# A change to a kernel

A Trainium2 kernel in raw Bass. Each change is traced through the code before it is run; then its result is given, and at the end why.

## The inputs

From the reference program:

~~~python
D_MODEL = 1024
BATCH = 1
SEQ = 512
DEPTH = 2
HEAD_DIM = 64
N_HEADS = 16
DIL_WINDOWS = (128, 512, 2048)
DIL_RATES = (1, 4, 16)
N_DIL = 3
N_KV_HEADS = 2
CMP_STRIDE = 16
CMP_LEN = 32
CMP_HIDDEN = 128
SEL_BLOCK = 64
N_SELECT = 16
SLIDE_WINDOW = 512
D_FF = 2816
Q_BLOCK = 128
ROPE_THETA = 10000.0
EPS = 1e-6
DEPTH_2 = 1
D_MIX = D_MODEL
D_LRU = D_MIX // 2
D_CONV = D_MIX - D_LRU
LRU_HEADS = 8
LRU_HEAD_DIM = D_LRU // LRU_HEADS
LRU_CONV_WIDTH = 4
LRU_C = 8.0
LRU_A_MIN = 0.9
LRU_A_MAX = 0.999
CONV_GROUPS = 8
CONV_GROUP_DIM = D_CONV // CONV_GROUPS
CONF_KERNEL = 31
PEER_HEADS = 8
PEER_N_KEYS = 128
PEER_N_EXPERTS = PEER_N_KEYS ** 2
PEER_D_QUERY = 256
PEER_HALF = PEER_D_QUERY // 2
PEER_TOPK = 16
PEER_BLOCK = 128
_drawn_inputs = setup_inputs
def setup_inputs(seed=0):
    out = dict(first_inputs(seed))
    for name, value in second_inputs(seed + 1).items():
        if name != "x":
            out[name + "_2"] = value
    return out
def setup_inputs(seed=0):
    import zlib
    import numpy as np
    out = dict(_drawn_inputs(seed))
    spreads = {}
    factors = {'a_q_gain': 6.881,
     'a_k_gain': 7.149,
     'kv_norm_g': 4.644,
     'kv_k_gain': 8.0,
     'b_q_gain': 8.0,
     'lru_b_rg_2': 36.591,
     'lru_b_ig_2': 7.661,
     'conf_norm_g_2': 13.964,
     'conf_norm_b_2': 15.289,
     'beta_lru_2': 17.473,
     'beta_conv_2': 18.682,
     'ffn_norm_g_2': 15.642,
     'final_norm_g_2': 8.694,
     'mix_norm_g_2': 2.744}
    for name, (base, spread) in spreads.items():
        noise = np.random.default_rng([zlib.crc32(name.encode()), seed]).standard_normal(out[name].shape)
        drawn = base * np.exp(spread * noise) if base else spread * noise
        out[name] = __import__('jax').numpy.asarray(drawn.astype(out[name].dtype))
    for name, factor in factors.items():
        out[name] = (out[name] * factor).astype(out[name].dtype)
    return out
~~~

## The kernel

This version passes the check below. Parts that the changes do not touch are left out, as marked.

~~~python
import concourse.bass as bass
import numpy as np
from concourse import mybir
from contextlib import ExitStack
F32 = mybir.dt.float32
F32R = mybir.dt.float32r
BF16 = mybir.dt.bfloat16
U32 = mybir.dt.uint32
ALU = mybir.AluOpType
ACT = mybir.ActivationFunctionType
AX = mybir.AxisListType
P = 128
T = 512
D = 1024
# ... lines 15 to 22 left out
NB = T // P
# ... lines 24 to 39 left out
def scratch(k, ctx, name, shape, dt=F32):
    k.made += 1
    return ctx.enter_context(k.nc.sbuf_tensor(f"{name}_{k.made}", shape, dt))
def signals(k, ctx, prefix, names):
    made = {n: ctx.enter_context(k.nc.semaphore(prefix + n)) for n in names}
    ctx.callback(lambda: [k.nc.gpsimd.sem_clear(sem) for sem in made.values()])
    return made
def two_step(eng, count, body, start=0):
    pairs = count // 2
    if pairs > 1:
        with eng.Fori(0, pairs) as i:
            body(i, start)
            body(i, start + 1)
    else:
        for c in range(start, start + 2 * pairs):
            body(0, c)
    if count % 2:
        body(0, start + count - 1)
# ... lines 58 to 63 left out
def split_hi(k, i, c):
    if isinstance(i, int) and i * 2 + c >= N_SLABS:
        return
    k.nc.scalar.wait_ge(k.raw_in[c % 2], 16 * (i + c // 2 + 1))
    k.nc.scalar.wait_ge(k.slab_used, 2 * i + c + 1)
    k.nc.scalar.activation(k.whi[:, c % 2, :], k.raw[:, c % 2, :], ACT.Copy).then_inc(k.hi_in, 1)
def split_lo(k, i, c):
    if isinstance(i, int) and i * 2 + c >= N_SLABS:
        return
    nc = k.nc
    nc.vector.wait_ge(k.hi_in, 2 * i + c + 1)
    nc.vector.tensor_tensor(k.wlo[:, c % 2, :], k.raw[:, c % 2, :], k.whi[:, c % 2, :].bitcast(F32),
                            ALU.subtract).then_inc(k.raw_free, 1)
# ... lines 77 to 79 left out
    mm = k.nc.tensor.matmul
    hi, lo = k.whi[:, slot, col:col + m], k.wlo[:, slot, col:col + m]
    mm(out, hi, rhs_hi, start=start, stop=False)
    mm(out, hi, rhs_lo, start=False, stop=False)
    return mm(out, lo, rhs_hi, start=False, stop=stop)
def mm3_moving(k, out, x_hi, x_lo, slot, col, n, start, stop):
    mm = k.nc.tensor.matmul
    hi, lo = k.whi[:, slot, col:col + n], k.wlo[:, slot, col:col + n]
    mm(out, x_hi, hi, start=start, stop=False)
    mm(out, x_hi, lo, start=False, stop=False)
    return mm(out, x_lo, hi, start=False, stop=stop)
# ... lines 91 to 93 left out
class Ada:
    def __init__(self, k, ctx, base, ring=ADA_RING):
# ... lines 96 to 116 left out
        k, ve = self.k, self.k.nc.vector
# ... lines 118 to 122 left out
        k, ve = self.k, self.k.nc.vector
        ve.wait_ge(self.s["used"], 16 * i + 8 * half + 8 + self.ring)
        at = bass.ds(16 * i + 8 * (half + self.base), KT)
# ... lines 126 to 128 left out
    def gains(self, groups):
        k, ve = self.k, self.k.nc.vector
        ve.wait_ge(self.s["read"], groups)
        for g in range(self.base, self.base + groups):
            m = k.mod[:, 8 * g:8 * g + 8]
            if g in (9, 10):
                if g == 10:
                    ins = ve.scalar_tensor_tensor(k.gain[:, 48:56], m, 1.0, col(k, "kv_g", 0, 8), ALU.add, ALU.mult)
# ... lines 137 to 140 left out
            if kind == 1:
                ins = ve.scalar_tensor_tensor(k.gain[:, at:at + 8], m, 1.0, col(k, "norm_g", at, 8), ALU.add, ALU.mult)
# ... lines 143 to 148 left out
        par_in, const, ones = signals(k, ctx, "init_", ("par_in", "const", "ones")).values()
        ada = Ada(k, ctx, 0, 2 * KT)
        ring = scratch(k, ctx, "norm_ring", [P, 2, T])
        blk = ctx.enter_context(nc.Block(no_gpsimd_drain=True))
        @blk.sync
        def _(sp):
            sp.dma_start(k.h[:], d["x"]).then_inc(const, 16)
            sp.dma_start(k.cols[:], d["cols"]).then_inc(par_in, 16)
            sp.dma_start(k.ident[:], d["ident"]).then_inc(const, 16)
            sp.wait_ge(const, 32)
            sp.sem_inc(k.n["h"], KT)
            sp.wait_ge(k.init_in[11], 16)
            load_slab(k, sp, 0, 0)
            load_slab(k, sp, 0, 1)
        @blk.gpsimd
        def _(gp):
            ada.load_c(gp, d)
            for m in range(2 * KT):
                ada.load(gp, d, 0, m)
        @blk.scalar
        def _(act):
            ada.silu_c(act)
            for t in range(KT):
                norm_square(k, act, t, t, ring)
            norm_warm(k, act)
            norm_std(k, act)
            split_hi(k, 0, 0)
        @blk.tensor
        def _(pe):
            pe.sem_inc(k.slab_used, 2)
            pe.wait_ge(ones, 1)
            for t in range(KT):
                norm_sum(k, pe, t, ring)
# ... lines 182 to 217 left out
    for _ in range(count):
        k.nc.tensor.matmul(bank(k, b), x, w, start=True, stop=True)
# ... lines 220 to 225 left out
        last = k.nc.tensor.matmul(bank(k, SUM_BANK, 1, b), total[:, b * P:(b + 1) * P], k.ones[:, 0:1],
                                  start=b == 0, stop=b == NB - 1)
# ... lines 228 to 234 left out
        last = k.nc.tensor.matmul(bank(k, SUM_BANK, 1, b), ring[:, n % 2, b * P:(b + 1) * P], k.ones[:, 0:1],
                                  start=n == 0 and b == 0, stop=n == KT - 1 and b == NB - 1)
# ... lines 237 to 247 left out
    V = k.nc.vector
# ... lines 249 to 253 left out
        last = k.nc.tensor.matmul(bank(k, rb, P, b * P), k.r4[:, 1, b:b + 1].to_broadcast([P, P]), k.ident[:],
                                  start=True, stop=True)
    last.then_inc(k.n["r"], 1)
def norm_high(k, act, stage, shift, between=None):
    for t in range(KT):
        act.wait_ge(k.n["scaled"], KT * k.heads + t + 1)
        k.nc.scalar.activation(k.xh[:, t, :], stage[:, t % 2, :], ACT.Identity,
                               bias=0.0 if shift is None else shift[:, t:t + 1]).then_inc(k.n["hi"], 1)
        if t == 2 and between:
            between()
def norm_low(k, ve, stage, gain, shift, rb, permuted=False, between=None):
    V = k.nc.vector
    ve.wait_ge(k.n["r"], k.heads + 1)
    def scaled(t):
        if t > 1:
            ve.wait_ge(k.n["lo"], KT * k.heads + t - 1)
        src, r, dst = k.h[:, t, :], bank(k, rb), stage[:, t % 2, :]
        if permuted:
            src = src.rearrange("p (m r) -> p r m", r=4)
            r = r.rearrange("p (m r) -> p r m", r=4)
            dst = dst.rearrange("p (r m) -> p r m", r=4)
# ... lines 275 to 286 left out
def mm3_tile(k, pe, t, outs, slot, cols):
    mm = k.nc.tensor.matmul
# ... lines 289 to 294 left out
        last = mm(out, k.whi[:, slot, c:c + P], k.xl[:, t, :], start=False, stop=t == KT - 1)
    return last
def mm3_tile_moving(k, pe, t, outs, slot, c, n):
    mm = k.nc.tensor.matmul
# ... lines 299 to 305 left out
        last = mm(out, k.xl[:, t, r * P:(r + 1) * P], k.whi[:, slot, c:c + n], start=False, stop=t == KT - 1)
    return last
def stage_ffn(k, name, norm, gate, d=None, ada_base=None):
# ... lines 309 to 313 left out
    with ExitStack() as ctx:
        hh = scratch(k, ctx, "hid_hi", [P, FT, T], F32R)
        hl = scratch(k, ctx, "hid_lo", [P, FT, T], F32R)
        sil = scratch(k, ctx, "silu", [P, 2, T], F32)
        ada = None
# ... lines 319 to 326 stand in the diff
                for c in range(6):
                    body(3 * i, c, i)
# ... lines 329 to 331 left out
        def _(sp):
            two_step(sp, n_in + n_out, lambda i, c: load_slab(k, sp, i, c), f + 2)
        if ada:
            @blk.gpsimd
            def _(gp):
                ada.load_c(gp, d)
# ... lines 338 to 343 stand in the diff
                act.wait_ge(k.slab_used, 2 * i + f + c + 3)
                act.wait_ge(hid_lo, 2 * i + c + 1)
                nc.scalar.activation(sil[:, c % 2, :], bank(k, c % 2), ACT.Silu).then_inc(silu_ready, 1)
                act.wait_ge(prod_ready, 2 * i + c + 3)
# ... lines 348 to 452 left out
def bank(k, b, n=T, at=0):
    return k.ps[:, b * T + at:b * T + at + n]
# ... lines 455 to 462 left out
def stage_project_dilated(k, d, hf, norm, qkT, vt, vw, mask):
    nc = k.nc
    f = FIRST["qkv"] + 18 * hf
    with ExitStack() as ctx:
        def sb(name, shape, dt=F32):
            return scratch(k, ctx, name, shape, dt)
        sq, a, b = (sb("dp_" + n, [P, T]) for n in ("sq", "a", "b"))
# ... lines 470 to 472 left out
        rinv = sb("dp_rinv", [P, 8])
# ... lines 474 to 476 left out
        blk = ctx.enter_context(nc.Block(no_gpsimd_drain=True))
# ... lines 478 to 483 left out
        def _(sp):
            sp.dma_start(rope[:], d["rope_perm"]).then_inc(s["const"], 16)
            sp.dma_start(gains[:], d["gains"][:, 0:6, :]).then_inc(s["const"], 16)
            if hf == 0:
                sp.dma_start(k.h_dram, k.h[:].rearrange("p k t -> p (k t)")).then_inc(s["kept"], 16)
                sp.dma_start(mask[:], d["mask_dil"]).then_inc(s["kept"], 16)
            two_step(sp, 18, lambda i, c: load_slab(k, sp, i, c), f + 2)
            if hf == 0:
                sp.wait_ge(s["kept"], 32)
        @blk.gpsimd
        def _(gp):
            gp.wait_ge(s["freed"], 16)
            gp.dma_start(k.v_dram.rearrange("r m n -> m r n"), vt[:, 0, :, :]).then_inc(k.v_in, 16)
            gp.wait_ge(k.v_in, 208 * hf + 16)
            for n, (first, _, _) in enumerate(WINDOWS):
                for r in range(NB):
                    gp.dma_start(vw[HD * (r % 2):HD * (r % 2) + HD, n, r // 2, :], k.v_dram[r, first:first + 64, :]).then_inc(k.v_in, 16)
            gp.wait_ge(k.v_in, 208 * hf + 208)
        @blk.tensor
        def _(pe):
            pe.sem_inc(s["tr"], 4)
# ... lines 505 to 619 left out
        def sb(name, shape, dt=F32):
            return scratch(k, ctx, name, shape, dt)
# ... lines 622 to 627 left out
        blk = ctx.enter_context(nc.Block(no_gpsimd_drain=True))
# ... lines 629 to 637 left out
        def _(sp):
            if hf == 1:
                for a, x in ((0, k.xh), (1, k.xl)):
                    sp.dma_start(x[:, 0:4, :].rearrange("p k t -> p (k t)").bitcast(F32),
                                 k.h[:, 4 * a:4 * a + 4, :].rearrange("p k t -> p (k t)")).then_inc(s["back"], 16)
                sp.wait_ge(s["back"], 32)
# ... lines 644 to 784 left out
        blk = ctx.enter_context(nc.Block(no_gpsimd_drain=True))
        o = k.h[:].rearrange("p k t -> p (k t)").rearrange("p (r n) -> p r n", r=NB)
        @blk.sync
        def _(sp):
            if attention:
                sp.wait_ge(s["tr"], KT)
            if attention or saved:
                sp.dma_start(k.h[:].rearrange("p k t -> p (k t)"), k.h_dram).then_inc(s["h_back"], 16)
            for c in range(4):
                load_slab(k, sp, 0, f + 2 + c)
# ... lines 795 to 897 left out
        def sb(name, shape, dt=F32):
            return scratch(k, ctx, name, shape, dt)
# ... lines 900 to 905 left out
        sq, t, a, b, rot = (sb("kv_" + n, [P, NB, 2, HD]) for n in ("sq", "t", "a", "b", "rot"))
        st = sb("kv_st", [P, 2, 8])
# ... lines 908 to 911 left out
        blk = ctx.enter_context(nc.Block(no_gpsimd_drain=True))
# ... lines 913 to 1070 left out
        def sb(name, shape, dt=F32):
            return scratch(k, ctx, name, shape, dt)
        sq, a, b = (sb("nq_" + n, [P, T]) for n in ("sq", "a", "b"))
# ... lines 1074 to 1083 left out
        blk = ctx.enter_context(nc.Block(no_gpsimd_drain=True))
# ... lines 1085 to 1111 left out
        def _(gp):
            nc.gpsimd.memset(kcp[:], 0.0).then_inc(s["zero"], 1)
            nc.gpsimd.memset(vcb[:], 0.0).then_inc(s["zero"], 1)
            nc.gpsimd.memset(vz[:, 0:16 * P].rearrange("p (n a d) -> p n a d", a=2, d=HD)[:, :, 0, :], 0.0).then_inc(s["zero"], 1)
            nc.gpsimd.memset(vz[:, 16 * P:16 * P + HD], 0.0).then_inc(s["zero"], 1)
            gp.wait_ge(s["trc"], 8)
            for h in range(1, 4):
                own, _ = own_rows(h)
                nc.gpsimd.tensor_copy(qs[own, h, :, :], qT[own, :, h // 2, :]).then_inc(s["qhi"], 1)
            gp.wait_ge(s["qhi"], 3)
# ... lines 1122 to 1261 left out
def stage_attend_nsa(k, d, qT, gates, rs, kk, kc, vz, vcb, qs, causal, mcmp):
    nc = k.nc
    NC, G, PAIRS = 32, 2 * NH, NH // 2
    with ExitStack() as ctx:
        def sb(name, shape, dt=F32):
            return scratch(k, ctx, name, shape, dt)
# ... lines 1268 to 1277 left out
        blk = ctx.enter_context(nc.Block(no_gpsimd_drain=True))
# ... lines 1279 to 1299 left out
        def _(gp):
            for h in range(4, NH):
                own, _, src = queries(h)
                gp.wait_ge(s["s"], item(4 * ((h - 4) // 2) + 2 + h % 2, 3) + 1)
                gp.wait_ge(s["s"], item_c((h - 4) // 2) + 1)
                nc.gpsimd.tensor_copy(qs[own, h % 4, :, :], src).then_inc(s["qhi"], 1)
# ... lines 1306 to 1581 left out
    V = k.nc.vector
# ... lines 1583 to 1591 left out
    V = k.nc.vector
    n = [0]
    def step(ins):
        n[0] += 1
        ins.then_inc(mx["lam"], 1)
        ve.wait_ge(mx["lam"], n[0])
    ve.wait_ge(mx["ex"], 2)
    e, q, q2, acc, m = (ls[:, j, :] for j in (1, 2, 3, 4, 5))
# ... lines 1600 to 1611 left out
    V = k.nc.vector
# ... lines 1613 to 1615 left out
    for n, (tap, to, at, size) in enumerate(((0, 2, 0, T - 2), (1, 1, 0, T - 1), (3, 0, 1, T - 1))):
# ... lines 1617 to 1626 left out
        blk = ctx.enter_context(nc.Block(no_gpsimd_drain=True))
        @blk.sync
        def _(sp):
            two_step(sp, 8, lambda i, c: load_slab(k, sp, i, c), f + 2)
            for dst, name in consts:
                sp.dma_start(dst[:], d[name]).then_inc(mx["const"], 16)
# ... lines 1633 to 1651 left out
            def step(i, c):
                if c > 0:
                    split_hi(k, i, f + c + 1)
                act.wait_ge(k.slab_used, 2 * i + f + c + 3)
                nc.scalar.activation(z[:, bass.ds(4 * i + 2 * c, 2), :],
                                     bank(k, 2 * (c % 2), 2 * T).rearrange("p (a t) -> p a t", a=2), ACT.Copy)\
                    .then_inc(s["read"], 1)
# ... lines 1659 to 1719 left out
def stage_branches(k, z, y, glu, acc, diag, xc, wgt, gones, rows, sel, ls, mx):
    nc = k.nc
    with ExitStack() as ctx:
# ... lines 1723 to 1735 left out
        blk = ctx.enter_context(nc.Block(no_gpsimd_drain=True))
# ... lines 1737 to 1861 left out
        def _(ve):
# ... lines 1863 to 1948 left out
            scaled(3)
# ... lines 1950 to 1970 stand in the diff
    return 2 + 3 * (j // 2) + j % 2 if j < 14 else 8 + j
def peer_order(pq, u):
# ... lines 1973 to 1975 left out
    return made + list(u[14:])
# ... lines 1977 to 1983 stand in the diff
            return lambda name, shape, dt=F32: scratch(k, stack, name, shape, dt)
        sb = into(ctx)
        sel = sb("peer_sel", [P, NB, 3, P])
        ge_flat = sb("px_act", [P, 4 * TD])
# ... lines 1988 to 1997 stand in the diff
            keys = sb("pr_keys", [P, 16, P])
            qt = sb("pr_qt", [P, 2, 2, T])
            sc, sc2 = sb("pr_s", [P, 2, 2, NB, P]), sb("pr_s2", [P, 2, NB, P])
            v, ix, ixf = sb("pr_v", [P, NB, 2, 16]), sb("pr_ix", [P, NB, 2, 16], U32), sb("pr_ixf", [P, NB, 2, 16], BF16)
            cand, cand2 = sb("pr_c", [P, NB, PAIRS]), sb("pr_c2", [P, NB, PAIRS])
            top, pos = sb("pr_top", [P, NB, 16]), sb("pr_pos", [P, NB, 16], U32)
            part_u, part_f = sb("pr_pu", [P, 4, NB, 16], U32), sb("pr_pf", [P, 4, NB, 16], BF16)
# ... lines 2005 to 2044 stand in the diff
            if between:
                between()
# ... lines 2047 to 2052 left out
        def store_act(sp, j):
            sp.wait_ge(s["ug"], 2 * j + 2 + 4)
            sp.dma_start(k.act_dram[j], ge[:, j % 2].rearrange("p c t -> p (c t)")).then_inc(s["act_out"], 16)
# ... lines 2056 to 2074 stand in the diff
                j = keys_at.get(m - 3)
# ... lines 2076 to 2089 stand in the diff
            sp.dma_start(gain[:], d["fin_g"]).then_inc(s["gain"], 16)
            for n, r in enumerate(ORDER):
                sp.wait_ge(s["o"], n + 1)
                sp.dma_start(out[r * P:(r + 1) * P, :], ot[:, n % 2, :]).then_inc(s[f"out{n % 2}"], 16)
# ... lines 2094 to 2096 left out
        def _(gp):
            asked = [0]
            def load_act(j):
                gp.wait_ge(s["act_free"], j + 1 + 2)
                if j >= 2:
                    gp.wait_ge(s["prod"], 2 * j - 2)
                gp.dma_start(ai[:, j % 2].rearrange("p c t -> p (c t)"), k.act_dram[j]).then_inc(a_in[j % 2], 16)
# ... lines 2104 to 2130 stand in the diff
                    load_act(j + 3)
                if j % 2 == 0 and j // 2 + 2 < N_U // 2:
# ... lines 2133 to 2155 left out
        def keys_of(pe, h, j, i, n, between=None):
            slab_ready(k, i, n)
            for half in range(2):
                pe.wait_ge(s["ug"], 4 * h + 2 * j + half + 1)
                for kt in range(KT):
                    last = mm3(k, bank(k, 2 * (j % 2) + half, TD), n % 2, kt * 256 + half * P, k.xh[:, kt, 0:TD],
                               k.xl[:, kt, 0:TD], kt == 0, kt == KT - 1)
# ... lines 2163 to 2176 stand in the diff
            slot = (f + AT_V + j) % 2
            for r in ((2, 0, 1) if first else range(NBD)):
                if first and r < 2:
                    pe.wait_ge(s["ug"], 2 * (N_U - 2 + r) + 2 + 4)
                tok = slice(r * P, (r + 1) * P)
                for dh in range(2):
                    for half in range(2):
                        at = half * D + dh * T
                        hi, lo = gh[:, j % 2, half, tok], gl[:, j % 2, half, tok]
# ... lines 2186 to 2191 left out
            if not final:
                last.then_inc(k.slab_used, 1)
# ... lines 2194 to 2203 stand in the diff
                keys_of(pe, 2 * i, 2 * c, 3 * i, f + 2 + 3 * c)
                scores(pe, i, c + 1)
                keys_of(pe, 2 * i, 2 * c + 1, 3 * i, f + 3 + 3 * c)
            two_step(pe, 7, head)
            for j in PLAIN:
                keys_of(pe, 0, j, 0, f + 8 + j)
                if j == PLAIN[0]:
                    pe.wait_ge(s["qc"], HEADS)
# ... lines 2212 to 2238 stand in the diff
            two_step(pe, N_U - TAIL_AT - 2, lambda i, c: keys_of(pe, i, c, i, f + 8 + c), TAIL_AT + 2)
            pe.wait_ge(s["htc"], 2 * NBD)
# ... lines 2241 to 2244 left out
        def _(act):
# ... lines 2246 to 2256 left out
            def gelu(h, j, i, n, half):
                if half == 0:
                    act.wait_ge(s["u"], 2 * h + j + 1)
                    act.wait_ge(s["act_free"], 2 * h + j + 1)
                else:
                    act.wait_ge(k.slab_used, 2 * i + n + 3)
                A(ge[:, j % 2, half, :], bank(k, 2 * (j % 2) + half, TD), ACT.Gelu_apprx_tanh).then_inc(s["ug"], 1)
# ... lines 2264 to 2283 stand in the diff
                    if half == 0 and not (isinstance(h, int) and 2 * h + j < 2):
                        act.wait_ge(k.slab_used, 2 * h + f + AT_V + j + 1)
# ... lines 2286 to 2292 stand in the diff
                split_hi(k, 3 * i, n + 1)
                query_copy(3 * i, c + 1, n)
# ... lines 2295 to 2301 left out
            for j in PLAIN:
                split_hi(k, 0, f + 8 + j + 1)
                if j == PLAIN[1]:
                    act.wait_ge(s["ht3"], 1)
# ... lines 2306 to 2349 stand in the diff
            his(0, 0)
            gelus(0, 63, 0, f + 8 + 63)
            def gelu_rows(at, n):
                act.wait_ge(s["row_used"], at + n)
                A(wts[:, at:at + n], dots[:, at:at + n], ACT.Gelu_apprx_tanh).then_inc(s["gelu"], 1)
            gelu_rows(0, P)
            def value_step(h, j):
                split_hi(k, h, f + AT_V + j + 1)
                his(h, j + 1)
# ... lines 2359 to 2366 left out
        def _(ve):
            V = nc.vector
            made = [0]
            def link(i, c, ins):
                made[0] += 1
                ins.then_inc(s["ch"], 1)
                ve.wait_ge(s["ch"], STEPS * (2 * i + c + 2) + made[0])
# ... lines 2374 to 2423 left out
            def names_and_gates(i, c):
# ... lines 2425 to 2433 left out
                for j in range(2):
                    which = part_f[:, j].rearrange("p r n -> p (r n)").unsqueeze(2).to_broadcast([P, NB * 16, 16])
# ... lines 2436 to 2439 left out
                    link(i, c, V.tensor_reduce(sel[:, :, j, bass.ds(32 * i + 16 * c, 16)], pr[:], AX.X, ALU.add))
# ... lines 2441 to 2478 stand in the diff
                V.scalar_tensor_tensor(acc, row_of(n), wts[:, bass.ds(turns * ROWS * i + n - P, 1)], acc,
                                       ALU.mult, ALU.add).then_inc(s["row_used"], 1)
            def weigh(at, n, count):
                ve.wait_ge(s["gelu"], count)
                V.tensor_tensor(wts[:, at:at + n], wts[:, at:at + n], sel[:, NBD, 2, at:at + n], ALU.mult).then_inc(s["w"], 1)
            def lows(h, j):
                for half in range(2):
                    V.wait_ge(s["hi"], 4 * h + 2 * j + half + 1)
                    V.tensor_tensor(gl[:, j % 2, half, :], pd[:, half, :], gh[:, j % 2, half, :].bitcast(F32),
# ... lines 2488 to 2494 stand in the diff
            def head(i, c):
# ... lines 2496 to 2504 left out
            split_lo(k, 0, f + 8 + PLAIN[0] + 1)
# ... lines 2506 to 2540 stand in the diff
                split_lo(k, 2 * i, f + AT_V + c + 1)
                if (c + 1) % 2 == 0:
                    V.wait_ge(g_in[((c + 1) // 2) % 2], 16 * i + 16 * ((c + 1) // 4) + 16)
# ... lines 2544 to 2556 left out
            ve.wait_ge(s["acc"], 1)
            for c in range(1, 5):
                value_step(0, c, 0, at, 0, value_ops(c))
# ... lines 2560 to 2566 stand in the diff
                at += value_ops(c)
# ... lines 2568 to 2572 left out
                    V.tensor_tensor(h_tok[:, r, :], h_tok[:, r, :], acc, ALU.add).then_inc(s["sum"], 1)
                    return
                ve.wait_ge(s["y"], r + 1)
                V.tensor_tensor(h_tok[:, r, :], h_tok[:, r, :], k.ps[:, 2 * r * T:2 * (r + 1) * T], ALU.add).then_inc(s["sum"], 1)
# ... lines 2577 to 2579 left out
                V.tensor_scalar(fin[:, 1, r:r + 1], fin[:, 0, r:r + 1], 1.0 / D, EPS, ALU.mult, ALU.add).then_inc(s["mean"], 1)
# ... lines 2581 to 2594 left out
def constants(np):
# ... lines 2596 to 2603 left out
    dist = 4 * (m[:, None, None, None] - key) + (r4[:, None] - r4[None, :])[None, :, :, None]
# ... lines 2605 to 2610 left out
    return dict(
        rope_perm=rope.reshape(P, 4, 2, HD), rope_nat=rope.reshape(NB, P, 2, HD).transpose(1, 0, 2, 3),
# ... lines 2613 to 2619 stand in the diff
    )
# ... lines 2621 to 2645 left out
def build(nc, d, out):
# ... lines 2647 to 2649 left out
    with ExitStack() as ctx:
        def sb(name, shape, dt=F32):
            return ctx.enter_context(nc.sbuf_tensor(name, shape, dt))
        k.cols = sb("cols", [P, N_COLS])
        k.mod = sb("mod", [P, COLS["b_ada"]])
        k.gain = sb("gain", [P, 56])
        k.gate = sb("gate", [P, 48])
        k.ident = sb("ident", [P, P])
# ... lines 2658 to 2681 left out
        k.kv_dram = {n: nc.dram_tensor(f"{n}_dram", shape, F32).ap() for n, shape in (
# ... lines 2683 to 2689 stand in the diff
            return k.gate[:, 24 * l + 8 * s:24 * l + 8 * s + 8]
# ... lines 2691 to 2704 left out
def layouts(np, x, c, norm_g, w_ada, b_ada, ffn_w_in, ffn_w_out, a_w_qkv, a_q_gain, a_k_gain, a_w_o, kv_norm_g,
# ... lines 2706 to 2719 left out
    def put(name, a, at=0):
# ... lines 2721 to 2739 left out
    ada = [np.asarray(w, f).T.reshape(-1, P, D)
# ... lines 2741 to 2748 left out
    a = dict(
        x=np.asarray(x, f)[0].T.reshape(KT, P, T).transpose(1, 0, 2),
        cols=np.concatenate([cols[n] for n in COLS], 1),
        ident=np.eye(P, dtype=f), c_rows=np.broadcast_to(np.asarray(c, f), (P, D)), w_ada=np.concatenate(ada, 0), slabs=slabs,
# ... lines 2753 to 2766 left out
~~~

## The check

Each version is built for the chip and then run in the instruction-level simulator with its race detector on. The run must end, and the outputs must be finite and agree with the reference within bounds. A version can fail by a data race, a semaphore race, a deadlock, NaN or inf, wrong values, a read of memory that it has not written, or a refusal by the build. The simulator fills memory that was never written with NaN and refuses most reads of bytes that still belong to an earlier tile.

## Change 1, to the kernel above

~~~diff
--- before.py
+++ after.py
@@ -319,8 +319,9 @@
         if ada_base is not None:
             ada = Ada(k, ctx, ada_base)
         total = ada.slots[0][:, 0:T] if ada else scratch(k, ctx, "norm_total", [P, T])[:]
-        silu_ready, prod_ready, hid_hi, hid_lo, y_ready = signals(
-            k, ctx, "ffn_", ("silu", "prod", "hid_hi", "hid_lo", "y")).values()
+        zero = None if ada else scratch(k, ctx, "gate_zero", [P, CLEAR])
+        silu_ready, prod_ready, hid_hi, hid_lo, y_ready, zero_set = signals(
+            k, ctx, "ffn_", ("silu", "prod", "hid_hi", "hid_lo", "y", "zero")).values()
         blk = ctx.enter_context(nc.Block(no_gpsimd_drain=True))
         def up_steps(eng, body):
             with eng.Fori(0, 3) as i:
@@ -338,6 +339,16 @@
                 with gp.Fori(0, 3) as i:
                     for m in range(2 * KT):
                         ada.load(gp, d, i, m)
+        else:
+            @blk.gpsimd
+            def _(gp):
+                nc.gpsimd.memset(zero[:], 0.0).then_inc(zero_set, 1)
+                gp.wait_ge(zero_set, 1)
+                whole = k.g_dram.rearrange("(p n) a -> p (n a)", p=P)
+                for m in range(N_CLEAR):
+                    if m >= 2:
+                        gp.wait_ge(k.zeroed, 16 * (m - 1))
+                    gp.dma_start(whole[:, m * CLEAR:(m + 1) * CLEAR], zero[:]).then_inc(k.zeroed, 16)
         @blk.scalar
         def _(act):
             def up(i, c, it):
@@ -1950,21 +1961,23 @@
             low(2)
             low(3)
 HEADS, TOPK = 8, 16
-STEPS = 22
+STEPS = 23
 N_U = 64
 AT_V = 8 + N_U
 PLAIN = (14, 15, 16)
-SPREAD_AT = 17
-LAST_AT = SPREAD_AT + 40
-TAIL_AT = LAST_AT + 4
+DOTS_AT = 17
+TAIL_AT = 61
 NBD = NB - 1
 TD = NBD * P
-ROWS = 4
-OPS_SPREAD = 3
-WIDE = 6
-N_WIDE = 40 * OPS_SPREAD
-OPS_TAIL = (4, 4)
+ROWS = 8
 N_OPS = 2 * P
+N_E = P * P
+CLEAR = 1536
+N_CLEAR = P * TD // CLEAR
+SPOTS_FIRST = 5 * NBD * 16
+SPOTS_STEP = 4
+def dot_ops(j):
+    return 0 if j < DOTS_AT else 2 + (36 * (j - DOTS_AT + 1) // 46 - 36 * (j - DOTS_AT) // 46) if j < 63 else 0
 def value_ops(j):
     return 0 if j == 0 else 2 if j < 61 else 4 if j < 63 else 0
 def slab_of_keys(j):
@@ -1977,7 +1990,6 @@
 def stage_peer(k, d, norm, out):
     nc = k.nc
     f = FIRST["peer"]
-    NG = TD // 32
     PAIRS = 4 * 16 + 12 * 4
     with ExitStack() as ctx:
         def into(stack):
@@ -1988,10 +2000,12 @@
         ge = ge_flat[:].rearrange("p (j c t) -> p j c t", j=2, c=2)
         norm_ring = ge_flat[:, 0:2 * T].rearrange("p (j t) -> p j t", j=2)
         rows, x_tok = sb("ph_rows", [P, ROWS, D]), sb("ph_x", [P, D])
+        spots = sb("ph_spots", [P, NBD, P], U32)
         names, dots, wts = sb("ph_names", [P, P], U32), sb("ph_dots", [P, P]), sb("ph_w", [P, P])
         acc = bank(k, 6, D)
         h_tok = sb("px_h", [P, NB, D])
-        fin = sb("px_fin", [P, 3, P])[:, :, 0:NB]
+        fin_spot = sb("px_fin", [P, 3, P])
+        fin, spot0 = fin_spot[:, :, 0:NB], fin_spot[:, 0, 8:8 + NBD]
         iota = sb("pr_iota", [P, P])
         with ExitStack() as part:
             sb = into(part)
@@ -2005,40 +2019,26 @@
             diff, ex, den = sb("pr_diff", [P, NB, 16]), sb("pr_ex", [P, NB, 16]), sb("pr_den", [P, 2, NB])
             eq, pr = sb("pr_eq", [P, NB, 16, 16], BF16), sb("pr_pr", [P, NB, 16, 16], BF16)
             iota16 = sb("pr_iota16", [P, 16], BF16)
-        with ExitStack() as part:
-            sb = into(part)
-            g = sb("ps_g", [P, 2, P, 32])
-            st = sb("ps_t", [P, 3, TD])
-            a, b = sb("ps_a", [P, 4, 4, P]), sb("ps_b", [P, 4, 4, P])
-            minus_i, minus_g, dist = sb("ps_mi", [P, TD]), sb("ps_mg", [P, TD]), sb("ps_dist", [P, P])
+            whole = pr[:].rearrange("p r n m -> p (r n m)")[:, 0:2 * NBD * 16].bitcast(F32).rearrange("p (r n) -> p r n", r=NBD)
         with ExitStack() as part:
             sb = into(part)
             ai = sb("px_ai", [P, 2, 2, TD])
-            gt = sb("px_g", [P, 2, NG, 4, 32])
+            gt = sb("px_g", [P, 2, 4, TD])
             pd = sb("px_pd", [P, 2, TD])
             gh, gl = sb("px_gh", [P, 2, 2, TD], F32R), sb("px_gl", [P, 2, 2, TD], F32R)
-            sq, ot, gain = sb("px_sq", [P, D]), sb("px_o", [P, 2, D]), sb("px_gain", [P, D])
+            gain = sb("px_gain", [P, D])
+        ot, sq = rows[:, 0:2, :], rows[:, 2, :]
         s = signals(k, ctx, "px_", (
-            "const", "i16", "qc", "smm", "sc", "ch", "sub", "ex", "u", "ug", "chained", "tr", "st", "ab", "dist", "act_a", "mm",
-            "g", "ht", "htc", "prod", "hi", "lo", "y", "sum", "sq", "mean", "std", "rinv", "o", "out0", "out1",
-            "act_out", "act_free", "g_out", "g_free", "names", "row_used", "ht3", "htc3", "x_tok", "acc", "gelu", "w", "gain"))
+            "const", "i16", "qc", "smm", "sc", "ch", "sub", "ex", "u", "ug",
+            "ht", "htc", "prod", "hi", "lo", "y", "sum", "sq", "mean", "std", "rinv", "o", "out0", "out1",
+            "act_out", "act_free", "names", "row_used", "ht3", "htc3", "x_tok", "acc", "gelu", "w", "gain"))
         row_in = list(signals(k, ctx, "px_", [f"row{j}" for j in range(ROWS)]).values())
-        wide_in = list(signals(k, ctx, "px_", [f"wide{j}" for j in range(WIDE)]).values())
+        spread_in = list(signals(k, ctx, "px_", [f"spread{j}" for j in range(NBD)]).values())
         def row_of(n):
-            if n >= N_WIDE:
-                return rows[:, (n - N_WIDE) % ROWS, :]
-            return rows[:, n % WIDE, :] if n % WIDE < ROWS else h_tok[:, n % WIDE - ROWS, :]
-        def row_signal(n):
-            return row_in[(n - N_WIDE) % ROWS] if n >= N_WIDE else wide_in[n % WIDE]
+            return rows[:, n % ROWS, :]
         a_in = list(signals(k, ctx, "px_", [f"ain{j}" for j in range(2)]).values())
         g_in = list(signals(k, ctx, "px_", [f"gin{j}" for j in range(2)]).values())
         blk = ctx.enter_context(nc.Block(no_gpsimd_drain=True))
-        def spread_steps(eng, body, last):
-            with eng.Fori(0, 5) as i:
-                for n in range(8):
-                    body(i, n)
-            for n in range(4):
-                last(n)
         def value_steps(eng, body, between=None):
             for c in range(1, 5):
                 body(0, c)
@@ -2056,19 +2056,13 @@
         def free_act(sp, j):
             sp.wait_ge(s["act_out"], 16 * j + 16)
             sp.sem_inc(s["act_free"], 1)
-        def store_gates(sp, m):
-            sp.wait_ge(s["g"], 8 * m + 8 + 4)
-            sp.dma_start(k.g_dram[m], g[:, m % 2].rearrange("p i t -> p (i t)")).then_inc(s["g_out"], 16)
-        def free_gates(sp, m):
-            sp.wait_ge(s["g_out"], 16 * m + 16)
-            sp.sem_inc(s["g_free"], 1)
         @blk.sync
         def _(sp):
             sp.dma_start(keys[:], d["keys"]).then_inc(s["const"], 16)
             sp.dma_start(iota[:], d["iota"]).then_inc(s["const"], 16)
             sp.dma_start(x_tok[:], d["ffn_rows"]).then_inc(s["const"], 16)
+            sp.dma_start(spot0, d["spot0"]).then_inc(s["const"], 16)
             sp.sem_inc(s["act_free"], 2)
-            sp.sem_inc(s["g_free"], 2)
             keys_at = {slab_of_keys(j): j for j in range(N_U)}
             for m in range(2, AT_V + 64):
                 load_slab(k, sp, 0, f + m)
@@ -2076,14 +2070,7 @@
                 if j is not None:
                     if j > 0:
                         free_act(sp, j - 1)
-                    if SPREAD_AT < j < TAIL_AT and (j - SPREAD_AT) % 4 == 0:
-                        free_gates(sp, (j - SPREAD_AT) // 4 - 1)
                     store_act(sp, j)
-                    if j < LAST_AT and (j - SPREAD_AT) % 4 == 3 and j > SPREAD_AT:
-                        store_gates(sp, (j - SPREAD_AT) // 4)
-                    if LAST_AT <= j < TAIL_AT and (j - LAST_AT) % 2:
-                        store_gates(sp, 10 + (j - LAST_AT) // 2)
-                        free_gates(sp, 10 + (j - LAST_AT) // 2)
                 if m == 3 + slab_of_keys(N_U - 1) + 1:
                     free_act(sp, N_U - 1)
             sp.wait_ge(s["prod"], 2)
@@ -2104,27 +2091,40 @@
             def load_gates(m):
                 if m >= 2:
                     gp.wait_ge(s["prod"], 4 * m - 4)
-                gp.dma_start(gt[:, m % 2].rearrange("p g i t -> p g (i t)"),
-                             k.g_dram[:, :, 128 * m:128 * m + 128].rearrange("g p n -> p g n")).then_inc(g_in[m % 2], 16)
+                gp.dma_start(gt[:, m % 2], k.g_dram[4 * m * P * TD:4 * (m + 1) * P * TD, :]
+                             .rearrange("(i p t) a -> p i (t a)", i=4, p=P)).then_inc(g_in[m % 2], 16)
             def gather(count):
                 for n in range(asked[0], min(asked[0] + count, N_OPS)):
-                    if n >= N_WIDE + ROWS:
+                    if n >= ROWS:
                         gp.wait_ge(s["row_used"], n - ROWS + 1)
-                    elif n >= WIDE:
-                        gp.wait_ge(s["row_used"], n - WIDE + 1)
                     gp.indirect_dma_start(row_of(n), None, d["peer_u" if n < P else "peer_v"],
-                                          bass.IndirectOffsetOnAxis(names[:, n % P:n % P + 1], 0)).then_inc(row_signal(n), 16)
+                                          bass.IndirectOffsetOnAxis(names[:, n % P:n % P + 1], 0)).then_inc(row_in[n % ROWS], 16)
                     asked[0] = n + 1
+            spot_list = [(c, r, 16 * c + n) for c in range(HEADS) for r in range(NBD) for n in range(16)]
+            spotted = [0]
+            def spread(count):
+                for c, r, n in spot_list[spotted[0]:spotted[0] + count]:
+                    if n == 16 * c:
+                        if r == 0:
+                            gp.wait_ge(s["ch"], STEPS * (c + 3))
+                        if c > 0:
+                            gp.wait_ge(spread_in[r], 16 * 16 * c)
+                    gp.indirect_dma_start(k.g_dram, bass.IndirectOffsetOnAxis(spots[:, r, n:n + 1], 0),
+                                          sel[:, r, 2, n:n + 1], None, compute_op=ALU.add).then_inc(spread_in[r], 16)
+                    spotted[0] += 1
+            gp.wait_ge(k.zeroed, 16 * N_CLEAR)
+            spread(SPOTS_FIRST)
             gp.wait_ge(s["names"], HEADS)
-            gather(WIDE)
-            for n in range(40):
-                gather(OPS_SPREAD)
-            gather(OPS_TAIL[0] - (WIDE - ROWS))
-            gp.wait_ge(s["g_free"], 12 + 2)
+            gather(ROWS)
+            for j in range(DOTS_AT, 63):
+                gather(dot_ops(j))
+                spread(SPOTS_STEP)
+            assert spotted[0] == len(spot_list)
+            for r in range(NBD):
+                gp.wait_ge(spread_in[r], 16 * P)
             for c in range(2):
                 load_gates(c)
                 load_act(c)
-            gather(OPS_TAIL[1])
             load_act(2)
             for j in range(63):
                 if j + 3 < N_U:
@@ -2163,14 +2163,6 @@
                 last.then_inc(k.slab_used if half else s["u"], 1)
                 if between:
                     between(half)
-        def gate_tokens(pe, i, q):
-            pe.wait_ge(s["ab"], 16 * i + q + 1)
-            pe.wait_ge(s["act_a"], 16 * i + q + 2)
-            pe.wait_ge(s["g"], 16 * i + q + 1)
-            for t in range(4):
-                last = nc.tensor.matmul(bank(k, 4 + q % 4, P, t * P), b[:, q % 4, t, :], a[:, q % 4, t, :],
-                                        start=True, stop=True)
-            last.then_inc(s["mm"], 1)
         def values(pe, h, j, first=False, final=False):
             pe.wait_ge(s["lo"], 4 * h + 2 * j + 2)
             slab_ready(k, h, f + AT_V + j)
@@ -2194,10 +2186,9 @@
         @blk.tensor
         def _(pe):
             pe.sem_inc(s["ug"], 4)
-            pe.sem_inc(s["mm"], 4)
             norm_start(k, pe, f)
             query(pe, 0, 0, f)
-            pe.wait_ge(s["const"], 48)
+            pe.wait_ge(s["const"], 64)
             scores(pe, 0, 0)
             def head(i, c):
                 query(pe, 3 * i, c + 1, f + 1 + 3 * c)
@@ -2212,27 +2203,11 @@
                     for q in range(KT):
                         last = nc.tensor.transpose(bank(k, 6, P, q * P), k.h[:, q, NBD * P:NB * P], k.ident[:])
                     last.then_inc(s["ht3"], 1)
-            pe.wait_ge(s["chained"], 1)
-            pe.wait_ge(s["htc3"], 1)
-            for j in range(3):
-                for r in range(NBD):
-                    last = nc.tensor.transpose(bank(k, 4 + j, P, r * P), sel[:, r, j, :], k.ident[:])
-                last.then_inc(s["tr"], 1)
-            def step(i, n):
-                keys_of(pe, 4 * i, SPREAD_AT + n, 4 * i, f + 8 + SPREAD_AT + n, lambda half: gate_tokens(pe, i, 2 * n + half))
-            def last_step(n):
-                def between(half):
-                    for q in range(2):
-                        gate_tokens(pe, 5, 4 * n + 2 * half + q)
-                keys_of(pe, 0, LAST_AT + n, 0, f + 8 + LAST_AT + n, between)
-            spread_steps(pe, step, last_step)
+            two_step(pe, TAIL_AT - DOTS_AT, lambda i, c: keys_of(pe, i, c, i, f + 8 + c), DOTS_AT)
             for half in range(2):
                 keys_of(pe, 0, TAIL_AT + half, 0, f + 8 + TAIL_AT + half)
                 for r in range(NBD):
-                    if half == 0:
-                        pe.wait_ge(s["g"], 4 * (TD // 16) + 4)
-                    else:
-                        pe.wait_ge(s["htc"], r + 1)
+                    pe.wait_ge(s["htc"] if half else s["htc3"], r + 1 if half else 1)
                     for q in range(4):
                         last = nc.tensor.transpose(bank(k, 4 + r, P, q * P), k.h[:, 4 * half + q, r * P:(r + 1) * P], k.ident[:])
                     last.then_inc(s["ht"], 1)
@@ -2264,20 +2239,6 @@
             def gelus(h, j, i, n):
                 for half in range(2):
                     gelu(h, j, i, n, half)
-            def distance(i, q):
-                act.wait_ge(s["act_a"], 16 * i + q + 1)
-                A(dist[:], iota[:], ACT.Abs, bias=minus_i[:, bass.ds(64 * i + 4 * q + 3, 1)]).then_inc(s["dist"], 1)
-            def own_token(i, q):
-                at = bass.ds(64 * i + 4 * q + 3, 1)
-                act.wait_ge(s["mm"], 16 * i + q + 1)
-                act.wait_ge(s["dist"], 16 * i + q + 1)
-                A(a[:, q % 4, 3, :], dist[:], ACT.Relu, scale=minus_g[:, at], bias=st[:, 2, at]).then_inc(s["act_a"], 1)
-            def gates_out(i, q):
-                act.wait_ge(s["mm"], 16 * i + q + 5)
-                if q % 8 == 0:
-                    act.wait_ge(s["g_free"], 2 * i + q // 8 + 1)
-                dst = g[:, q // 8, :, 4 * (q % 8):4 * (q % 8) + 4].rearrange("p i t -> p t i")
-                A(dst, bank(k, 4 + q % 4).rearrange("p (t i) -> p t i", t=4), ACT.Copy).then_inc(s["g"], 1)
             def his(h, j):
                 for half in range(2):
                     act.wait_ge(s["prod"], 4 * h + 2 * j + half + 1)
@@ -2286,7 +2247,6 @@
                     A(gh[:, j % 2, half, :], pd[:, half, :], ACT.Copy).then_inc(s["hi"], 1)
             norm_high(k, act, norm_ring, norm[1])
             query_copy(0, 0, f)
-            act.sem_inc(s["g"], 4)
             score_copy(0, 0)
             def head(i, c):
                 n = f + 1 + 3 * c
@@ -2306,44 +2266,14 @@
                     A(h_tok[:, NBD, :], bank(k, 6, D), ACT.Copy).then_inc(s["htc3"], 1)
                     exps(0, 7)
                 gelus(0, j, 0, f + 8 + j)
-            for j in range(3):
-                act.wait_ge(s["tr"], j + 1)
-                A(st[:, j, :], bank(k, 4 + j, TD), ACT.Copy).then_inc(s["st"], 1)
-            A(minus_g[:], bank(k, 6, TD), ACT.Copy, scale=-1.0).then_inc(s["st"], 1)
-            A(minus_i[:], bank(k, 4, TD), ACT.Copy, scale=-1.0).then_inc(s["st"], 1)
-            act.wait_ge(s["st"], 5)
-            act.sem_inc(s["act_a"], 1)
-            for q in range(2):
-                distance(0, q)
-                own_token(0, q)
-            def gates_of(i, q, ahead=True):
-                if ahead:
-                    distance(i, q + 2)
-                gates_out(i, q)
-                if ahead:
-                    own_token(i, q + 2)
-            def step(i, n):
-                at = 4 * i, SPREAD_AT + n, 4 * i, f + 8 + SPREAD_AT + n
-                split_hi(k, 4 * i, f + 8 + SPREAD_AT + n + 1)
-                for half in range(2):
-                    gelu(*at, half)
-                    gates_of(i, 2 * n + half)
-            def last_step(n):
-                split_hi(k, 0, f + 8 + LAST_AT + n + 1)
-                for half in range(2):
-                    gelu(0, LAST_AT + n, 0, f + 8 + LAST_AT + n, half)
-                    for q in range(4 * n + 2 * half, 4 * n + 2 * half + 2):
-                        gates_of(5, q, q < 14)
-            spread_steps(act, step, last_step)
             def tail(h, j):
                 split_hi(k, h, f + 8 + j + 1)
                 gelus(h, j, h, f + 8 + j)
+            two_step(act, TAIL_AT - DOTS_AT, tail, DOTS_AT)
             for half in range(2):
                 tail(0, TAIL_AT + half)
                 for r in range(NBD):
                     act.wait_ge(s["ht"], NBD * half + r + 1)
-                    if half == 0 and r == 0:
-                        act.wait_ge(s["row_used"], N_WIDE)
                     A(h_tok[:, r, T * half:T * half + T], bank(k, 4 + r), ACT.Copy).then_inc(s["htc"], 1)
             two_step(act, N_U - TAIL_AT - 3, tail, TAIL_AT + 2)
             split_hi(k, 0, f + AT_V)
@@ -2441,38 +2371,30 @@
                 at = bass.ds(32 * i + 16 * c, 16)
                 V.scalar_tensor_tensor(names[:, at], sel[:, NBD, 0, at], float(P), sel[:, NBD, 1, at], ALU.mult, ALU.add)\
                     .then_inc(s["names"], 1)
+                link(i, c, V.scalar_tensor_tensor(whole, sel[:, 0:NBD, 0, at], float(P), sel[:, 0:NBD, 1, at],
+                                                  ALU.mult, ALU.add))
+                V.scalar_tensor_tensor(spots[:, :, at], whole, float(TD), spot0.unsqueeze(2).to_broadcast([P, NBD, 16]),
+                                       ALU.mult, ALU.add)
                 ve.wait_ge(s["ex"], 2 * i + c + 1)
                 link(i, c, V.tensor_reduce(den[:, 0, :], ex[:], AX.X, ALU.add))
                 link(i, c, V.reciprocal(den[:, 1, :], den[:, 0, :]))
                 link(i, c, V.tensor_tensor(sel[:, :, 2, bass.ds(32 * i + 16 * c, 16)], ex[:],
                                            den[:, 1, :].unsqueeze(2).to_broadcast([P, NB, 16]), ALU.mult))
                 assert made[0] == STEPS
-            def one_hots(i, q, at_i):
-                if at_i is not None:
-                    ve.wait_ge(s["mm"], at_i)
-                for t in range(3):
-                    at = bass.ds(64 * i + 4 * q + t, 1)
-                    V.tensor_scalar(a[:, q % 4, t, :], iota[:], st[:, 0, at], st[:, 2, at], ALU.is_equal, ALU.mult)
-                which = st[:, 1, bass.ds(64 * i + 4 * q, 4)].unsqueeze(2).to_broadcast([P, 4, P])
-                V.tensor_tensor(b[:, q % 4, :, :], which, iota[:].unsqueeze(1).to_broadcast([P, 4, P]),
-                                ALU.is_equal).then_inc(s["ab"], 1)
             def products(h, j):
                 V.wait_ge(a_in[j % 2], 16 * h + 16 * (j // 2) + 16)
                 for half in range(2):
                     if half == 0 and not (isinstance(h, int) and 2 * h + j < 1):
                         V.wait_ge(s["lo"], 4 * h + 2 * j)
-                    gv = gt[:, (j // 2) % 2, :, 2 * (j % 2) + half, :]
-                    V.tensor_tensor(pd[:, half, :].rearrange("p (g t) -> p g t", g=NG),
-                                    ai[:, j % 2, half, :].rearrange("p (g t) -> p g t", g=NG), gv, ALU.mult)\
-                        .then_inc(s["prod"], 1)
+                    V.tensor_tensor(pd[:, half, :], ai[:, j % 2, half, :], gt[:, (j // 2) % 2, 2 * (j % 2) + half, :],
+                                    ALU.mult).then_inc(s["prod"], 1)
             def row_ready(turns, i, n):
-                past = (n - N_WIDE) // ROWS if n >= N_WIDE else n // WIDE
-                ve.wait_ge(row_signal(n), 16 * (turns * i + past + 1))
+                ve.wait_ge(row_in[n % ROWS], 16 * (turns * i + n // ROWS + 1))
             def dot(turns, i, n):
                 row_ready(turns, i, n)
                 row = row_of(n)
                 V.scalar_tensor_tensor(row, row, 1.0, x_tok[:], ALU.mult, ALU.mult,
-                                       accum_out=dots[:, bass.ds(turns * WIDE * i + n, 1)]).then_inc(s["row_used"], 1)
+                                       accum_out=dots[:, bass.ds(turns * ROWS * i + n, 1)]).then_inc(s["row_used"], 1)
             def add_row(turns, i, n):
                 row_ready(turns, i, n)
                 ve.wait_ge(s["row_used"], turns * ROWS * i + n)
@@ -2488,7 +2410,7 @@
                                     ALU.subtract).then_inc(s["lo"], 1)
             ve.sem_inc(s["ch"], 2 * STEPS)
             norm_low(k, ve, norm_ring, norm[0], norm[1], 5)
-            ve.wait_ge(s["const"], 48)
+            ve.wait_ge(s["const"], 64)
             V.tensor_copy(iota16[:], iota[:, 0:16]).then_inc(s["i16"], 1)
             ve.wait_ge(s["i16"], 1)
             best_of_each(0, 0)
@@ -2506,35 +2428,19 @@
             best_of_pairs(0, 7)
             split_lo(k, 0, f + 8 + PLAIN[1] + 1)
             names_and_gates(0, 7)
-            ve.sem_inc(s["chained"], 1)
             split_lo(k, 0, f + 8 + PLAIN[2] + 1)
             ve.wait_ge(s["htc3"], 1)
             V.scalar_tensor_tensor(x_tok[:], h_tok[:, NBD, :], k.r4[:, 1, NBD:NB], x_tok[:], ALU.mult, ALU.mult)\
                 .then_inc(s["x_tok"], 1)
-            ve.wait_ge(s["st"], 3)
-            for q in range(4):
-                one_hots(0, q, None)
             ve.wait_ge(s["x_tok"], 1)
-            def step(i, n):
-                split_lo(k, 4 * i, f + 8 + SPREAD_AT + n + 1)
-                for q in range(2):
-                    one_hots(i, 2 * n + 4 + q, 16 * i + 2 * n + q + 5)
-                for m in range(OPS_SPREAD):
-                    dot(8 * OPS_SPREAD // WIDE, i, OPS_SPREAD * n + m)
-            def last_step(n):
-                split_lo(k, 0, f + 8 + LAST_AT + n + 1)
-                if n < 3:
-                    for q in range(4):
-                        one_hots(5, 4 * n + 4 + q, 80 + 4 * n + q + 5)
-            spread_steps(ve, step, last_step)
-            at = 40 * OPS_SPREAD
-            for n in range(3):
-                split_lo(k, 0, f + 8 + TAIL_AT + n + 1)
-                if n == 2:
+            at = 0
+            for j in range(DOTS_AT, N_U):
+                split_lo(k, 0, f + 8 + j + 1)
+                if j == 63:
                     V.wait_ge(g_in[0], 16)
                     products(0, 0)
                     lows(0, 0)
-                for m in range(OPS_TAIL[n] if n < 2 else 0):
+                for m in range(dot_ops(j)):
                     dot(0, 0, at)
                     at += 1
             def value_step(i, c, turns, at, of, ops):
@@ -2560,7 +2466,7 @@
                 at += value_ops(c)
             with ve.Fori(0, 14) as i:
                 for c in range(1, 5):
-                    value_step(i + 1, c, 2, at + 2 * (c - 1), i, value_ops(c))
+                    value_step(i + 1, c, 1, at + 2 * (c - 1), i, value_ops(c))
             at += 14 * 8
             for c in range(61, 63):
                 value_step(0, c, 0, at, 0, value_ops(c))
@@ -2613,7 +2519,7 @@
         mask_dil=np.concatenate([band, np.broadcast_to(np.concatenate([rate4, rate16], 1)[:, None], (P, NB, 256))], 2),
         mask_causal=np.concatenate([np.zeros((P, 384)), rate4], 1),
         mask_cmp=np.where((ends[None, None, :] <= t[:, :, None]) & (np.arange(32) < 31), 0.0, NEG),
-        iota=np.broadcast_to(np.arange(P, dtype=f), (P, P)),
+        iota=np.broadcast_to(np.arange(P, dtype=f), (P, P)), spot0=np.arange(TD, dtype=f).reshape(NBD, P).T,
         group_ones=np.kron(np.eye(2), np.ones((HD, HD))),
         group_sel=np.kron(np.eye(2), np.ones((HD, 1))),
         group_rows=np.kron(np.eye(8), np.ones((1, HD))).reshape(8, 4, P),
@@ -2683,7 +2589,8 @@
             ("kT", [HD, 2, 2, T]), ("vn", [P, 2, NB, P]), ("kcT", [HD, 2, 31]), ("vc", [31, 2, HD]))}
         k.v_dram = nc.dram_tensor("v_dram", [NB, P, T], F32).ap()
         k.act_dram = nc.dram_tensor("act_dram", [64, P, 2 * TD], F32).ap()
-        k.g_dram = nc.dram_tensor("gate_dram", [TD // 32, P, P * 32], F32).ap()
+        k.g_dram = nc.dram_tensor("gate_dram", [N_E * TD, 1], F32).ap()
+        k.zeroed = ctx.enter_context(nc.semaphore("zeroed"))
         def ga(l, s):
             return k.gain[:, 24 * l + 8 * s:24 * l + 8 * s + 8], k.mod[:, shift_of(l, s):shift_of(l, s) + 8]
         def gt(l, s):
~~~

### Trace

1. The diff, hunk by hunk.
 - stage_ffn: new `zero` [P, 1536], semaphore `zero_set`, and a gpsimd block that clears `k.g_dram` with 32 DMAs on `k.zeroed`.
 - Constants: STEPS 23, `dot_ops`, ROWS 8, CLEAR, SPOTS_*.
 - stage_peer buffers: `spots`, `spot0` inside `px_fin`, `whole` over `pr`, the ps_ part removed, `gt` reshaped, `ot` and `sq` laid over `rows`.
 - Semaphores: the gate chain and `wide_in` go; `spread_in[3]` comes.
 - sync: gate stores removed, `spot0` loaded, const reaches 64.
 - gpsimd: scatter-add `spread`, new `load_gates`, new gather schedule.
 - tensor and scalar: the gate matmuls go; `two_step` over j = 17..60; the transposes wait on htc3.
 - vector: `whole` and `spots` added, one_hots removed, dots rescheduled, loop stride 1×8.
 - Build: `spot0` constant, `g_dram` as [N_E*TD, 1], semaphore `zeroed`.

2. Clear geometry. N_E*TD = 16384·384 = 6291456; over 128 partitions that is 49152 per row, and N_CLEAR = 128·384/1536 = 32 with 32·1536 = 49152. Every word is covered, and `zero` is written by a memset that `zero_set` orders before the first DMA.

3. Vector chain. One new `link` (for `whole`) takes 22 to 23, matching `assert made[0] == STEPS`. The base is 2·23, and head c ends at 23·(c+3), which is exactly `gp.wait_ge(s["ch"], STEPS * (c + 3))`. The `spots` write has no increment: can a scatter-add read it early? Later linked instructions on Vector follow it; the Trainium skill gives ScalarE, VectorE and GpSimdE strict FIFO queues, and three links complete before the awaited count. `whole` is 96 bf16 elements, hence 48 fp32, of `pr`, whose last reader was the linked reduce. The largest index is 16383·384+383 = 6291455, under 2^24, so fp32 holds it exactly.

4. Scatter. Within one (c, r) batch a single DMA covers 128 distinct tokens, so no index repeats in a DMA, as the Trainium skill requires. Across n, the 16 experts of one head differ. Across heads an expert may repeat; `gp.wait_ge(spread_in[r], 16 * 16 * c)` waits for all 16·c issued DMAs of that r, a complete count. Across r the tokens differ. Before the gate loads, `spread_in[r] >= 16·128` is again the complete count. Count: 240 + 46·4 = 424 ≥ 384, so the assertion holds.

5. Gate layout. The index is (key1·128 + key2)·384 + token. `load_gates(m)` takes keys 4m..4m+3 with partition key2, giving [P, 4, 384]. `products` uses `2 * (j % 2) + half` in slot (j//2)%2: j = 0 reads keys 0 and 1, j = 1 keys 2 and 3, j = 63 keys 126 and 127. That agrees with the removed one-hot matmul, where key2 chose the partition.

6. Rows. Sum of dot_ops over 17..62 is 92 + 36 = 128. Gathers reach 8 + 128 = 136, so the lead is 8 rows. Gather n = 8 waits row_used 1; n = 135 waits 128. Slot 0 has one DMA outstanding at a time; n = 8 needs row_in[0] 32. In the value loop, 4 steps of 2 rows match `turns * ROWS` = 8; at starts at 136 and ends at 136 + 112 + 8 = 256. Later `gather` calls lie in lines left out.

7. Removed waits. `h_tok` no longer holds rows, so the wait on N_WIDE has nothing left to guard. Bank 6 is written again by PE only after htc3, the signal of Act's copy out of it. Act's earlier copies out of banks 4 and 5 precede htc3 in its program as far as printed; some readers are left out. Loads of `ai` and `gt` over the pr_ area follow the `ch` count of head 7, after the chain has consumed scores and exponentials. `two_step` over 44 steps gives j = 17+2i and 18+2i; `keys_of` waits ug 4i+2c+half+1, the same form as the retained tail loop.

8. `ot` and `sq` over rows 0..2: final sums are issued on Vector after the last add_row, and the downstream writers hang on those sums. `spot0` sits in columns 8..10 of `px_fin` and `fin` in 0..3; both printed const waits were raised to 64. This closes on the printed waits.

9. Clear throttle: which DMA meets each wait?
 `if m >= 2: gp.wait_ge(k.zeroed, 16 * (m - 1))`
 At m = 2, DMAs 0 and 1 are both issued, each adding 16 to the same semaphore, and the wait is for 16. No wait stands between them. At m = 17 the wait is 256 with 272 posted in flight or done; at m = 31 it is 480 with 496. The last DMA's increments can stand in for the previous one's. The Trainium skill's DMA page says the participating engines finish independently, that two DMAs through the same engine are not ordered, and warns of exactly this sharing of one semaphore by two DMAs in flight. So value 16 at m = 2 is reachable by DMA 0's completions, DMA 1's, or a mixture. The source is constant and destinations are disjoint, so no value depends on the order; the wait itself remains ambiguous.
 Printed code elsewhere avoids this: `raw_in[c % 2]`, `out{n%2}`, `ain{j}` and `gin{j}` are split by slot, and `free_act(j - 1)` precedes `store_act(j)`.

10. End of that block: is the read of `zero` closed before its space is released? The last wait, 480, precedes DMA 31; nothing in the gpsimd body waits for 512. The block has `no_gpsimd_drain=True`, and `zero` leaves with the ExitStack. The full 512 wait is only in stage_peer. Reads by the last DMAs are therefore unordered with whatever the following stage writes at that address. Its addresses are not printed, so the overlap is probable rather than shown; this would be a data race later than step 9. How many calls lack `ada` is also left out.

11. Weighing. Arithmetic, layout, row schedule and scatter ordering close. Two weak places remain, both in the clearing loop. The ambiguous wait at m = 2 is met first and exists on every schedule, since DMAs 0 and 1 are always issued without a separating wait. The release of `zero` comes later and depends on addresses. The forecast is a semaphore race on `zeroed`; the doubt is whether the detector treats successive increments of the same gpsimd queue as ordered.

Verdict before the run: it fails with a semaphore race (chance of passing: 35 in 100).

### Result

The version failed with a semaphore race.

~~~text
SemaphoreRace: Pool (I-15730) waits for semaphore $136 zeroed >= 16, which can be met by Pool (I-15727) (incremented it to 16) and also by Pool (I-15728) (incremented it to 32): on hardware the wait may pass after either.
~~~

## Trying a fix

Step 9 found it: I-15730 is the m = 2 wait for `zeroed` >= 16, and I-15727 and I-15728 are clearing DMAs 0 and 1. Every wait must count all DMAs issued before it; waiting for `16 * m` does. Step 10's missing wait for 512 is added too.

~~~diff
--- before.py
+++ after.py
@@ -347,7 +347,8 @@
                 whole = k.g_dram.rearrange("(p n) a -> p (n a)", p=P)
                 for m in range(N_CLEAR):
-                    if m >= 2:
-                        gp.wait_ge(k.zeroed, 16 * (m - 1))
+                    if m >= 1:
+                        gp.wait_ge(k.zeroed, 16 * m)
                     gp.dma_start(whole[:, m * CLEAR:(m + 1) * CLEAR], zero[:]).then_inc(k.zeroed, 16)
+                gp.wait_ge(k.zeroed, 16 * N_CLEAR)
         @blk.scalar
         def _(act):
~~~

Before DMA m exactly m DMAs have been issued, so `16 * m` is their full count and DMA m's increments come after the wait. The last wait, 512, holds `zero` until its reads end. No deadlock arises if `stage_ffn` runs once without `ada`, which is likely. The main risk is a hidden second fault: the scatter-adds of one batch are in flight together on `k.g_dram`, and a check by whole tensor rather than by index would call them a race. Chance of passing: 66 in 100.

The patched version passed the check.

The run confirms that the patched version passes the check; it was not run on a chip. The patch cures the fault but gives up the overlap of two clearing DMAs. "Every wait must count all DMAs issued before it" is too strong: one semaphore per parity would also serve. That `stage_ffn` runs once without `ada` guesses at left-out lines, and a second run would let waits pass early, not deadlock. The added wait for 512 was not tested alone.

## Why change 1 failed

A wait for at least a count is ambiguous when an increment that it does not count can stand in for one that it counts and is ordered neither after the wait nor after the increments that it counts. The DMA page of the Trainium skill gives the basis: engines finish independently, so two DMAs in flight on one semaphore can fill one count together. Nothing protected these lines before the change, which brought in the whole loop.

The reported wait itself harms no data on a chip: it only throttles, each DMA reads the same constant `zero`, the destinations are disjoint, and the scatter waits for the full 16·32 = 512. For this fault only the checker objects.

The trace in hindsight. The forecast was right. Step 9 decided it, and its later numbers recount: 256 against 272 at m = 17, 480 against 496 at m = 31.

Step 10's second fault, the reads of `zero` not awaited at the end of the block, is closed in the patched version, whose last wait there reaches 512. Whether it would have been reported was not run, and it rested on unprinted addresses. Step 11's doubt is settled: the checker does not treat successive DMA increments from Pool as ordered.

Steps 6, 7 and 8 leaned partly on left-out lines; the patched version keeps that code and passed.

To carry over. When a change adds a DMA loop that throttles on one semaphore, check that each wait asks for the total of every increment issued so far on it, or that each increment it leaves out is ordered after the ones it counts. A wait one DMA behind can be met by the newer DMA when nothing orders the newer DMA after the older one.
